# A change to a kernel

A Trainium2 kernel in Tile. Each change is traced through the code before it is run; then its result is given, and at the end why.

## The inputs

From the reference program:

~~~python
D_MODEL = 1024
BATCH = 1
SEQ = 1024
DEPTH = 1
DEC_BATCH = 8
DEC_SEQ = 1
PAST_LEN = 2048
PAGE_SIZE = 128
D_MIX = D_MODEL
D_RWKV = D_MIX // 2
D_ATTN = D_MIX - D_RWKV
HEAD_DIM = 64
H_RWKV = D_RWKV // HEAD_DIM
N_Q_HEADS = D_ATTN // HEAD_DIM
N_KV_HEADS = max(1, N_Q_HEADS // 4)
GQA_GROUP = N_Q_HEADS // N_KV_HEADS
D_KV = N_KV_HEADS * HEAD_DIM
D_DECAY_LORA = 32
D_AAA_LORA = 32
D_GATE_LORA = 96
D_SHIFT = 3 * D_RWKV + D_DECAY_LORA + D_AAA_LORA + D_GATE_LORA
D_IN_PROJ = D_SHIFT + D_ATTN + 2 * D_KV
WINDOW = 128
ATTN_BLOCK = 128
ROPE_DIM = HEAD_DIM // 4
ROPE_THETA = 500000.0
ATTN_SCALE = HEAD_DIM ** -0.5
D_FF = 4 * D_MODEL
RMS_EPS = 1e-6
LNX_EPS = 64e-5
NEG_INF = -1e30
kernel_name = 'hymba_rwkv7_swa_sink_decode_step'
_first_inputs = setup_inputs
~~~

The reference program's inputs, by name, type and shape:

~~~text
x_prompt: float32 [1, 1024, 1024]
x_sample: float32 [8, 1, 1024]
state_wkv: float32 [1, 8, 8, 64, 64]
state_shift: float32 [1, 8, 1, 1696]
cache_k_win: float32 [1, 8, 128, 2, 64]
cache_v_win: float32 [1, 8, 128, 2, 64]
norm_mix_w: float32 [1, 1024]
w_in: float32 [1, 1024, 2464]
mu_shift: float32 [1, 1696]
w0: float32 [1, 512]
w_decay_up: float32 [1, 32, 512]
a0: float32 [1, 512]
w_a_up: float32 [1, 32, 512]
w_g_up: float32 [1, 96, 512]
k_k: float32 [1, 512]
k_a: float32 [1, 512]
r_k: float32 [1, 8, 64]
ln_x_w: float32 [1, 512]
ln_x_b: float32 [1, 512]
q_norm_w: float32 [1, 64]
k_norm_w: float32 [1, 64]
sinks: float32 [1, 8]
w_out: float32 [1, 1024, 1024]
norm_ffn_w: float32 [1, 1024]
w_ffn_up: float32 [1, 1024, 4096]
w_ffn_down: float32 [1, 4096, 1024]
~~~

## The kernel

This version passes the check below. Parts that the changes do not touch are left out, as marked.

~~~python
import math
from contextlib import ExitStack
import numpy as np
import concourse.bacc as bacc
import concourse.bass as bass
import concourse.tile as tile
from concourse import mybir
from concourse.bass_utils import run_bass_kernel_spmd
F32 = mybir.dt.float32
F32R = mybir.dt.float32r
ALU = mybir.AluOpType
AF = mybir.ActivationFunctionType
AX = mybir.AxisListType
MUL, ADD, SUB, MAX, POW = ALU.mult, ALU.add, ALU.subtract, ALU.max, ALU.pow
NT = 1032
NP = 1024
NS = 8
QS = [(0, 256), (256, 256), (512, 256), (768, 264)]
OC = [(0, 512), (512, 256), (768, 264)]
WR, WH, SM = 4, 3, 3
CW = math.exp(-0.5)
RMS_EPS = 1e-6
LNX_EPS = 64e-5
NEG = -1e30
CST = {}
def _consts():
    parts, off = [], 0
    def add(name, a):
        nonlocal off
        a = np.asarray(a, np.float32)
        b = np.zeros((128, a.shape[1]), np.float32)
        b[: a.shape[0]] = a
        CST[name] = (off, a.shape[1])
        parts.append(b)
        off += a.shape[1]
# ... lines 36 to 59 left out
    for pt in range(128):
# ... lines 61 to 63 left out
def _rope_tables():
    inv = (500000.0 ** (-np.arange(8) * 0.125)).astype(np.float32)
    pos = np.concatenate([np.arange(NP), np.full(NS, 2048)]).astype(np.float32)
    ang = (inv[:, None] * pos[None]).astype(np.float32).astype(np.float64)
    c = np.ones((128, NT), np.float32)
    s = np.zeros((128, NT), np.float32)
    for r in range(128):
        if r % 64 < 16:
            c[r] = np.cos(ang[r % 8])
            s[r] = np.sin(ang[r % 8])
    return np.stack([c, s], 1)
PF = {}
def layout(inp):
# ... lines 77 to 80 left out
    def tiles(w):
        K, F = w.shape
        return w.reshape(2, K // 256, 128, F // 128, 128).transpose(3, 0, 2, 1, 4)
# ... lines 84 to 96 left out
    def add(name, v, rows=128):
        v = v.reshape(-1, rows)
        b = np.ones((v.shape[0], 128), np.float32)
        b[:, :rows] = v
        PF[name] = sum(c.shape[0] for c in cols)
        cols.append(b)
# ... lines 103 to 116 left out
    d["sinks_s"] = np.tile(g["sinks"][0], 8)[:, None]
# ... lines 118 to 122 left out
    def bhx(v):
        return np.broadcast_to(v.reshape(v.shape[0], 8, 1, 64), (8, 8, 2, 64)).reshape(128, 64)
    def half(v):
        return np.broadcast_to(v.reshape(v.shape[0], 8, 2, 32), (8, 8, 2, 32)).reshape(128, 32)
# ... lines 127 to 138 left out
OUTS = {
# ... lines 140 to 149 left out
def build(tc, A, stop=None):
    nc = tc.nc
    V, S, G, T, SP = nc.vector, nc.scalar, nc.gpsimd, nc.tensor, nc.sync
    PSUM = bass.MemoryType.PSUM
    es = ExitStack()
    def pool(name, side=None, space=None):
        kw = dict(reuse_waits="tile") if space is None else dict(space=space)
        if side:
            kw["side"] = side
        return tc.tile_pool(name=name, bufs=1, **kw)
    def act(out, in_, func=AF.Copy, **kw):
        S.activation(out=out, in_=in_, func=func, **kw)
    def tt(e, out, a, b, op):
        e.tensor_tensor(out=out, in0=a, in1=b, op=op)
    def ts(e, out, a, s1, op0, s2=None, op1=None):
        if op1 is None:
            e.tensor_scalar(out=out, in0=a, scalar1=s1, scalar2=None, op0=op0)
        else:
            e.tensor_scalar(out=out, in0=a, scalar1=s1, scalar2=s2, op0=op0, op1=op1)
    def stt(out, a, s, b, op0, op1):
        V.scalar_tensor_tensor(out=out, in0=a, scalar=s, in1=b, op0=op0, op1=op1)
    def mm(out, lhsT, rhs, start=True, stop=True):
        T.matmul(out, lhsT, rhs, start=start, stop=stop)
    def red(out, in_, op):
        V.tensor_reduce(out=out, in_=in_, op=op, axis=AX.X)
    def bc(ap, shape):
        return ap.to_broadcast(shape)
    PS = {}
    def psum_phase(name, bufs):
        if PS:
            PS["cm"].__exit__(None, None, None)
        cm = pool(name, space=PSUM)
        PS.update(cm=cm, p=cm.__enter__(), b=bufs)
    def pt(shape, tag, name):
        return PS["p"].tile(shape, F32, tag=tag, bufs=PS["b"][tag], name=name)
    def run(*streams):
        live = [(iter(gens), [], width) for gens, width in streams]
        while live:
            for st in list(live):
                src, active, width = st
                while len(active) < width:
                    g = next(src, None)
                    if g is None:
                        break
                    active.insert(0, g)
                for g in list(active):
                    if next(g, active) is active:
                        active.remove(g)
                if not active and len(active) < width:
                    g = next(src, None)
                    if g is None:
                        live.remove(st)
                    else:
                        active.append(g)
    const = es.enter_context(pool("const", "left"))
    dram = es.enter_context(pool("dram", space=bass.MemoryType.DRAM))
    wp = es.enter_context(pool("w", "left"))
    rwc = es.enter_context(pool("rwc", "right"))
    zone = ExitStack()
    hp = zone.enter_context(pool("h", "left"))
    ap_ = zone.enter_context(pool("attn", "left"))
    rws = ExitStack()
    xsp = rws.enter_context(pool("xs", "right"))
    rp = rws.enter_context(pool("rw", "right"))
    rf = rws.enter_context(pool("rwf", "right"))
    psum_phase("psA", {"d": 3, "a": 2, "z": 1, "c": 1, "y": 1})
    XT = {}
    def load_x(c):
        c0, n = QS[c]
        xt = hp.tile([128, 8, n], F32, tag="xt", bufs=1, name="xt")
        for k in range(0, 8, 2):
            SP.dma_start(xt[:, k:k + 2, :], A["xT"][:, k:k + 2, c0:c0 + n])
        XT[c] = xt
    load_x(0)
    ncst = sum(n for _, n in CST.values())
    cst = const.tile([128, ncst], F32, name="cst")
    SP.dma_start(cst, A["cst"])
    C = {k: cst[:, o:o + n] for k, (o, n) in CST.items()}
    ident = C["ident"]
    npf = PF["n"]
    pf = const.tile([128, npf], F32, name="pf")
    SP.dma_start(pf, A["pf"])
    def par(n, i=0):
        return pf[:, PF[n] + i:PF[n] + i + 1]
    pm = const.tile([128, 1], F32, name="pm")
    G.memset(pm, -0.5)
    mixd = dram.tile([128, 8, NT], F32, name="mixd")
    zscr = dram.tile([3, 8, 512], F32, name="zscr")
    lop = [0, 1, 1]
    def load_half(src, M=128):
        raw = wp.tile([128, 4, M], F32, tag="wr", bufs=WR, name="wraw")
        SP.dma_start(raw, src)
        hi = wp.tile([128, 4, M], F32R, tag="wh", bufs=WH, name="whi")
        act(hi, raw)
        lo = wp.tile([128, 4, M], F32R, tag="wl", bufs=WH, name="wlo")
        lop[0] += 1
        tt(G if lop[1] and lop[0] % 3 == 0 else V, lo, raw, hi.bitcast(F32), SUB)
        return hi, lo
    def mm3(ps, w, xh, xl):
        for k in range(8):
            hi, lo = w[k // 4]
            j = k % 4
            mm(ps, hi[:, j, :], xh[:, k, :], start=(k == 0), stop=False)
            mm(ps, hi[:, j, :], xl[:, k, :], start=False, stop=False)
            mm(ps, lo[:, j, :], xh[:, k, :], start=False, stop=(k == 7))
    def split(hi, lo, src, e=None):
        act(hi, src)
        tt(e or V, lo, src, hi.bitcast(F32), SUB)
    def rms_bcast(pl, ssq, n, name):
        nb = (n + 127) // 128
        pr = pt([128, nb], "d", "ps_" + name)
        for b in range(nb):
            mm(pr[:, b:b + 1], ssq[:, 128 * b:128 * b + 128], C["ones"])
        rs = pl.tile([128, 4], F32, tag="rs", bufs=2, name="rs_" + name)[:, :nb]
        ts(V, rs, pr, 1.0 / 1024, MUL, RMS_EPS, ADD)
        tt(G, rs, rs, bc(pm, [128, nb]), POW)
        pb = pt([128, n], "d", "pb_" + name)
        for b in range(nb):
            w = min(128, n - 128 * b)
            mm(pb[:, 128 * b:128 * b + w], bc(rs[:, b:b + 1], [128, 128]), ident[:, :w])
        return pb
    HH = [None, None]
    def hprep(c):
        c0, n = QS[c]
        if c not in XT:
            load_x(c)
        xt = XT[c]
        e = V if c == 0 else G
        ssq = hp.tile([128, 384], F32, tag="ssq", bufs=1, name="ssq")
        if n % 128:
            G.memset(ssq[:, n:384], 1.0)
        for k in range(8):
            if k == 0:
                act(ssq[:, :n], xt[:, k, :], AF.Square)
            else:
                sq = hp.tile([128, n], F32, tag="hf", bufs=3, name="sq")
                act(sq, xt[:, k, :], AF.Square)
                tt(e, ssq[:, :n], ssq[:, :n], sq, ADD)
        yield
        pb = rms_bcast(hp, ssq, n, f"m{c}")
        hi = hp.tile([128, 8, n], F32R, tag="hh", bufs=1, name="hh")
        lo = hp.tile([128, 8, n], F32R, tag="hl", bufs=1, name="hl")
        for k in range(8):
            hf = hp.tile([128, n], F32, tag="hf", bufs=3, name="hf")
            stt(hf, xt[:, k, :], par("norm_mix_w", k), pb, MUL, MUL)
            split(hi[:, k, :], lo[:, k, :], hf, G if k % 2 else V)
        HH[:] = [hi, lo]
        if c < 3:
            load_x(c + 1)
    def dense(src, M, c, consumer):
        n = QS[c][1]
        w = [load_half(src[i], M) for i in range(2)]
        ps = pt([M, n], "d", "ps_d")
        mm3(ps, w, *HH)
        r = consumer(c, n, ps)
        if r is not None:
            yield from r
        yield
    dv = rwc.tile([128, 14 + 4 * 6], F32, name="dv")
# ... lines 309 to 316 left out
    fp = rwc.tile([128, 4, 4], F32, name="fp")
# ... lines 318 to 326 left out
    wdec = rwc.tile([33, 512], F32, name="wdec")
    SP.dma_start(wdec, A["w_dec"])
    wga = rwc.tile([128, 512], F32, name="wga")
    SP.dma_start(wga, A["w_ga"])
    ssf = rwc.tile([128, 2, 8], F32, name="ssf")
    SP.dma_start(ssf, A["ssf"])
    ps9 = rwc.tile([128, 20, 9], F32, name="ps9")
    G.memset(ps9[:, 19, :], 0.0)
    mixs = rwc.tile([128, 8, 8], F32, name="mixs")
    pcol = rwc.tile([128, 14, 2], F32, name="pcol")
    qs = rwc.tile([128, 4, 8], F32, name="qs")
    qb = rwc.tile([128, 8, 8], F32, name="qb")
    G.memset(qb, 0.0)
    krs = rwc.tile([128, 8], F32, name="krs")
    sinks = rwc.tile([128, 8], F32, name="sinks")
    sinks_s = rwc.tile([64, 1], F32, name="sinks_s")
    SP.dma_start(sinks, A["sinks"])
    SP.dma_start(sinks_s, A["sinks_s"])
    def p9(i, P, rows, o):
        G.tensor_copy(ps9[:rows, i, 0:8], P[:rows, o:o + 8])
        G.tensor_copy(ps9[:rows, i, 8:9], P[:rows, o - 1:o])
    def shifted(rows, mui, dst_fn, i9):
        def consumer(c, n, ps):
            P = hp.tile([128, 1 + n], F32, tag="P", bufs=2, name="P")[:rows]
# ... lines 351 to 356 left out
            a = hp.tile([128, n], F32, tag="Pa", bufs=1, name="Pa")[:rows]
# ... lines 358 to 363 left out
    TW, GL, XQ = {}, {}, {}
    def lora(c):
        n = QS[c][1]
        tw = TW[c] = rwc.tile([33, n], F32, tag="tw", bufs=2, name="tw")
        gl = GL[c] = rwc.tile([128, n], F32, tag="gl", bufs=2, name="gl")
        G.memset(tw[32:33, :], 1.0)
        def dst(t, j, rows):
            def f(c, n, P, a, mu):
                m = min(n, 256)
                stt(t[:rows, :m], P[:, :m], mu, a[:, :m], MUL, ADD)
                if m < n:
                    stt(t[:rows, m:], ssf[:rows, j, :], mu, a[:, m:], MUL, ADD)
                if j == 0:
                    act(t[0:32, :], t[0:32, :], AF.Tanh)
                else:
                    act(t[0:96, :], t[0:96, :], AF.Tanh, scale=0.5)
                    ts(G, t[0:96, :], t[0:96, :], 0.5, MUL, 0.5, ADD)
            return f
        yield dense(A["w_wl"], 32, c, shifted(32, 0, dst(tw, 0, 32), 19))
        yield dense(A["w_in"][0], 128, c, shifted(128, 1, dst(gl, 1, 128), 18))
    def pair_tiles(c):
        yield from lora(c)
        xq = XQ[c] = xsp.tile([128, 12, 256], F32, tag="xq", bufs=2, name="xq")
        for p in range(4):
            for j in range(3):
                def dst(c, n, P, a, mu, j=j, p=p):
                    stt(xq[:, 3 * p + j, :], P[:, 0:256], mu, a[:, 0:256], MUL, ADD)
                yield dense(A["w_in"][1 + 3 * p + j], 128, c, shifted(128, 2 + 4 * j + p, dst, 4 * j + p))
    def ctile(name, bufs=2):
        return ap_.tile([128, 264], F32, tag=name, bufs=bufs, name=name)
    def head_rs(sq, n, name):
        nb = n // 128
        pr = pt([128, 3, 2], "d", "ps_" + name)
        for b in range(nb):
            mm(pr[:, b, :], sq[:, 128 * b:128 * b + 128], C["sel2"])
        rs = ap_.tile([128, 3, 2], F32, tag="hrs", bufs=2, name="hrs")
        ts(V, rs[:, :nb], pr[:, :nb], 1.0 / 64, MUL, RMS_EPS, ADD)
        if n % 128:
            mm(pr[:8, nb, :], sq[:, 128 * nb:128 * nb + 8], C["sel2"])
            G.memset(rs[:, nb, :], 1.0)
            ts(V, rs[:8, nb, :], pr[:8, nb, :], 1.0 / 64, MUL, RMS_EPS, ADD)
            nb += 1
        tt(G, rs[:, :nb], rs[:, :nb], bc(pm.unsqueeze(2), [128, nb, 2]), POW)
        return rs
    def bcast_rs(pb, rs, n):
        nb = (n + 127) // 128
        rep = ap_.tile([128, 3, 2, 64], F32, tag="rep", bufs=1, name="rep")
        V.tensor_copy(rep[:, :nb], bc(rs[:, :nb, :].unsqueeze(3), [128, nb, 2, 64]))
        for b in range(nb):
            w = min(128, n - 128 * b)
            mm(pb[:, 128 * b:128 * b + w], rep[:w, b].rearrange("p a b -> p (a b)"), ident[:w, :w])
    RT = {}
    def rope(out, xin, c, n):
        t1 = ctile("t1", 1)
        tt(G, t1[:, :n], xin, RT[c][:, 0, :n], MUL)
        ps = pt([128, n], "d", "ps_rope")
        mm(ps, C["rope"], xin)
        tt(V, out, ps, RT[c][:, 1, :n], MUL)
        tt(V, out, out, t1[:, :n], ADD)
    KR, KS, VT, QT = {}, {}, {}, {}
    def kcons(c, n, ps):
        c0 = QS[c][0]
        RT[c] = ap_.tile([128, 2, n], F32, tag="ropet", bufs=1, name="ropet")
        SP.dma_start(RT[c], A["ropet"][:, :, c0:c0 + n])
        sq, kw = ctile("qsq"), ctile("qw")
        act(sq[:, :n], ps, AF.Square)
        act(kw[:, :n], ps)
        if c == 3:
            p9(16, kw, 128, 256)
        kr = KR[c] = ap_.tile([128, 128 + n], F32, tag="kr", bufs=2, name="kr")
        ks = KS[c] = ap_.tile([128, 384], F32, tag="ks", bufs=2, name="ks")
        if c:
            G.tensor_copy(kr[:, 0:128], KR[c - 1][:, 256:384])
            G.tensor_copy(ks[:, 0:128], KS[c - 1][:, 256:384])
        yield
        rs = head_rs(sq, n, "krs")
        yield
        pb = pt([128, n], "d", "pb_k")
        bcast_rs(pb, rs, n)
        stt(kw[:, :n], kw[:, :n], par("k_w"), pb, MUL, MUL)
        yield
        rope(kr[:, 128:128 + n], kw[:, :n], c, n)
        act(ks[64:128, 128:384], kr[0:64, 128:384])
        act(ks[0:64, 128:384], kr[64:128, 128:384])
        if c == 3:
            G.tensor_copy(krs, kr[:, 384:392])
    def vcons(c, n, ps):
        vw = ctile("qw")
        act(vw[:, :n], ps)
        if c == 3:
            p9(17, vw, 128, 256)
        vt = VT[c] = ap_.tile([128, 2, 128], F32, tag="vt", bufs=3, name="vt")
        yield
        pv = pt([128, 2, 128], "d", "ps_v")
        for b in range(2):
            T.transpose(pv[:, b, :], vw[:, 128 * b:128 * b + 128], ident)
        V.tensor_copy(vt, pv)
    def qcons(qt):
        def consumer(c, n, ps):
            qr = ap_.tile([128, n], F32, tag=f"qr{qt}", bufs=1, name="qr")
            rs8 = ap_.tile([128, 2, 2], F32, tag=f"rs8{qt}", bufs=1, name="rs8")
            QT[qt] = qr, rs8
            sq, qw = ctile("qsq"), ctile("qw")
            act(sq[:, :n], ps, AF.Square)
            act(qw[:, :n], ps, AF.Copy, scale=par("q_w"))
            yield
            rope(qr, qw[:, :n], c, n)
            rs = head_rs(sq, n, "qrs")
            ts(G, rs8, rs[:, :2, :], 0.125, MUL, 0.0, ADD)
            if c == 3:
                yield
                rep = ap_.tile([128, 2, 64], F32, tag="reps", bufs=1, name="reps")
                V.tensor_copy(rep[:8], bc(rs[:8, 2, :].unsqueeze(2), [8, 2, 64]))
                pb = pt([128, 8], "d", "pb_q")
                mm(pb, rep[:8].rearrange("p a b -> p (a b)"), ident[:8, :8])
                tt(V, qs[:, qt, :], qr[:, 256:264], pb, MUL)
                for x in range(2):
                    o = 64 * (qt // 2)
                    G.tensor_copy(qb[o:o + 64, :, 2 * qt + x], qs[64 * x:64 * x + 64, qt, :])
        return consumer
    def kvq_tiles(c):
        yield dense(A["w_in"][17], 128, c, kcons)
        yield dense(A["w_in"][18], 128, c, vcons)
        for qt in range(4):
            yield dense(A["w_in"][13 + qt], 128, c, qcons(qt))
    def attn(c, qt):
        qr, rs8 = QT[qt]
        kv = qt // 2
        st = ap_.tile([128, 6, 2, 2], F32, tag="st", bufs=3, name="st")
        sms = []
        for x in range(2):
            src = (KR if x == kv else KS)[c]
            ps = pt([128, 2, 256], "d", "ps_s")
            for j in range(2):
                o = 128 if c == 0 and j == 0 else 0
                mm(ps[:, j, o:], qr[64 * x:64 * x + 64, 128 * j:128 * j + 128],
                   src[64 * x:64 * x + 64, 128 * j + o:128 * j + 256])
            sm = ap_.tile([128, 2, 256], F32, tag="sm", bufs=SM, name="sm")
            if c == 0:
                G.memset(sm[:, 0, :128], NEG)
                tt(V, sm[:, 0, 128:], ps[:, 0, 128:], C["amask"][:, 128:], ADD)
                tt(V, sm[:, 1, :], ps[:, 1, :], C["amask"], ADD)
            else:
                tt(V, sm, ps, bc(C["amask"].unsqueeze(1), [128, 2, 256]), ADD)
            red(st[:, 0, x, :], sm, MAX)
            sms.append(sm)
        yield
        sk = bc(sinks[:, 2 * qt:2 * qt + 2].unsqueeze(2), [128, 2, 2])
        r8 = rs8.rearrange("p n x -> p x n")
        tt(V, st[:, 0], st[:, 0], r8, MUL)
        tt(V, st[:, 0], st[:, 0], sk, MAX)
        ts(V, st[:, 1], st[:, 0], -1.0, MUL)
        tt(V, st[:, 2], sk, st[:, 0], SUB)
        act(st[:, 3], st[:, 2], AF.Exp)
        for x in range(2):
            for j in range(2):
                act(sms[x][:, j, :], sms[x][:, j, :], AF.Exp, scale=rs8[:, j, x:x + 1],
                    bias=st[:, 1, x, j:j + 1], accum_out=st[:, 4, x, j:j + 1])
        tt(V, st[:, 4], st[:, 4], st[:, 3], ADD)
        V.reciprocal(out=st[:, 5], in_=st[:, 4])
        for x in range(2):
            for j in range(2):
                ts(V, sms[x][:, j, :], sms[x][:, j, :], st[:, 5, x, j:j + 1], MUL)
        pTs = []
        for x in range(2):
            yield
            pp = pt([128, 2, 2, 128], "d", "ps_pt")
            pT = ap_.tile([128, 2, 2, 128], F32, tag="pT", bufs=2, name="pT")
            for j in range(2):
                for b in range(2):
                    if c + j + b > 0:
                        T.transpose(pp[:, j, b, :], sms[x][:, j, 128 * b:128 * b + 128], ident)
            if c == 0:
                act(pT[:, 0, 1, :], pp[:, 0, 1, :])
                act(pT[:, 1], pp[:, 1])
            else:
                act(pT, pp)
            pTs.append(pT)
        yield
        po = pt([128, 2, 128], "d", "ps_o")
        for x in range(2):
            for j in range(2):
                bs = [b for b in range(2) if c + j + b > 0]
                for b in bs:
                    jb = j + b - 1
                    vt = VT[c][:, jb] if jb >= 0 else VT[c - 1][:, 1]
                    mm(po[64 * x:64 * x + 64, j, :], vt[:, 64 * kv:64 * kv + 64],
                       pTs[x][:, j, b, :], start=(b == bs[0]), stop=(b == 1))
        ot = ap_.tile([128, 256], F32, tag="ot", bufs=1, name="ot")
        V.tensor_copy(ot, po.rearrange("p j t -> p (j t)"))
        SP.dma_start(mixd[:, 4 + qt, 256 * c:256 * c + 256], ot)
    FT = {"t": ([128, 512], 2), "ff": ([128, 2, 512], 1), "E1": ([128, 2, 4, 65], 1), "E2": ([128, 2, 4, 65], 1),
          "bk": ([128, 2, 4, 2, 64], 1), "Ms": ([128, 32, 32], 1), "Xs": ([128, 8, 32], 1), "xt": ([128, 8, 32], 1)}
    BT = {"T11": ([128, 8, 32], 1), "Z1": ([128, 8, 32], 1), "R0": ([128, 2, 64], 2), "Hs": ([128, 2, 64], 2),
          "ym": ([128, 3, 8], 1), "ty": ([128, 512], 2)}
    def ft(tag, name=None):
        pl, (sh, b) = (rf, FT[tag]) if tag in FT else (rp, BT[tag])
        return pl.tile(sh, F32, tag=tag, bufs=b, name=name or tag)
    def rtile(shape, tag):
        return rp.tile(shape, F32, tag=tag, bufs=1, name=tag)
    sets, Hst, hcur = [], [], [0, 0]
    def new_sets():
        for i in range(2):
            e = dict(AT=rtile([128, 2, 2, 4, 128], f"AT{i}"), BK=rtile([128, 2, 4, 128], f"BK{i}"),
                     UV=rtile([128, 2, 4, 2, 64], f"UV{i}"), ar=rtile([128, 2, 4, 2, 64], f"ar{i}"),
                     X=rtile([128, 2, 4, 64], f"X{i}"), bv=rtile([128, 2, 256], f"bv{i}"),
                     sc=rtile([128, 2, 5], f"sc{i}"), rs2=rtile([128, 2, 4], f"rs2{i}"),
                     ms=dram.tile([2, 2, 2, 4, 32, 32], F32, name=f"ms{i}"),
                     xd=dram.tile([2, 8, 4, 2, 2, 4, 32], F32, name=f"xd{i}"))
            G.memset(e["X"], 0.0)
            sets.append(e)
            Hst.append([rtile([128, 2, 64], f"H{i}_{j}") for j in range(2)])
# ... lines 576 to 578 left out
    def front(d):
        q, p0 = d // 2, 2 * (d % 2)
        e = sets[d % 2]
        tw, gl, xq = TW[q], GL[q], XQ[q]
        xr, xk, xv = [xq[:, 3 * p0 + j:3 * p0 + j + 4:3, :] for j in range(3)]
        U = [(u, p0 + u, slice(128 * (p0 + u), 128 * (p0 + u) + 128)) for u in range(2)]
# ... lines 585 to 648 left out
        Ms, Xs = ft("Ms"), ft("Xs")
# ... lines 650 to 657 left out
        BK, UV = e["BK"], e["UV"]
# ... lines 659 to 695 left out
    def back(d):
# ... lines 697 to 721 left out
        H = Hst[dd][hcur[dd] % 2]
# ... lines 723 to 728 left out
        py = pt([128, 2, 2, 2, 64], "y", "py")
        for c in range(4):
# ... lines 731 to 763 left out
            H = Hn
# ... lines 765 to 781 left out
        yield
        pyT = pt([128, 2, 2, 128], "z", "pyT")
        for u in range(2):
            for b in range(2):
                i = 4 * u + 2 * b
                T.transpose(pyT[:, u, b, :], yc[:, i:i + 2, :].rearrange("p h i -> p (h i)"), ident)
        o1 = ft("ty", "o1").rearrange("p (u t) -> p u t", u=2)
        b4 = lambda t: t.rearrange("p (b e t) -> p b e t", b=2, e=2)
        for u in range(2):
            lw = par("ln_x_w", p0 + u)
            stt(o1[0:64, u], pyT[0:64, u].rearrange("p b t -> p (b t)"), lw[0:64], bv[0:64, u], MUL, ADD)
            for e_ in range(2):
                stt(b4(o1[:, u])[64:128, :, e_], pyT[64:128, u, :, 64 - 64 * e_:128 - 64 * e_], lw[64:128],
                    b4(bv[:, u])[64:128, :, e_], MUL, ADD)
        yield
        pg = pt([128, 2, 256], "z", "pg")
        for u in range(2):
            p = p0 + u
            mm(pg[:, u], wga[0:96, 128 * p:128 * p + 128], GL[q][0:96, 0:256])
        for u in range(2):
            stt(o1[:, u], o1[:, u], par("ln_x_b", p0 + u), pg[:, u], ADD, MUL)
        SP.dma_start(mixd[:, p0:p0 + 2, t0:t0 + 256], o1)
    def rwkv(q):
        run(([front(2 * q)], 1))
        run(([front(2 * q + 1)], 1), ([back(2 * q)], 1))
        run(([back(2 * q + 1)], 1))
    def tails(sp):
        SP.dma_start(A["o_kws"][:, 0:127, :], A["ck"][:, 1:128, :])
        SP.dma_start(A["o_vws"][:, 0:127, :], A["cv"][:, 1:128, :])
        SP.dma_start(A["o_vwp"], VT[3][:, 1, :])
        kwt = sp.tile([128, 2, 128], F32, tag="p9t", bufs=1, name="kwt")
        ps = pt([128, 2, 128], "d", "ps_kw")
        T.transpose(ps[:, 0, :], KR[3][:, 256:384], ident)
        T.transpose(ps[:8, 1, :], krs, ident)
        V.tensor_copy(kwt[:, 0, :], ps[:, 0, :])
        V.tensor_copy(kwt[:8, 1, :], ps[:8, 1, :])
        SP.dma_start(A["o_kwp"], kwt[:, 0, :])
        SP.dma_start(A["o_kws"][:, 127, :], kwt[:8, 1, :])
    def decode(sp):
        kc = sp.tile([128, 8, 128], F32, tag="big", bufs=2, name="kc")
        vc = sp.tile([128, 8, 128], F32, tag="big", bufs=2, name="vc")
        SP.dma_start(kc[:, :, 0:127], A["ck_f"][:, :, 1:128])
        SP.dma_start(vc[0:127, :, :], A["cv_t"][1:128, :, :])
        G.tensor_copy(kc[:, :, 127], krs)
        ps = pt([9, 2, 128], "d", "ps_t9kv")
        for j in range(2):
            mm(ps[:, j, :], ps9[:, 16 + j, :], ident)
        kv9 = sp.tile([9, 2, 128], F32, name="kv9")
        V.tensor_copy(kv9, ps)
        SP.dma_start(A["o_vws"][:, 127, :], kv9[0:8, 1, :])
        vd = dram.tile([8, 128], F32, name="vd")
        SP.dma_start(vd, kv9[0:8, 1, :])
        SP.dma_start(vc[127:128, :, :], vd.unsqueeze(0))
        pss = pt([128, 64], "d", "ps_ss")
        for b in range(8):
            mm(pss[:, 8 * b:8 * b + 8], kc[:, b, :], qb[:, b, :])
        ss = sp.tile([128, 64], F32, name="ss")
        V.tensor_copy(ss, pss)
        psT = pt([64, 128], "d", "ps_sT")
        T.transpose(psT, ss, ident)
        sst = sp.tile([64, 8], F32, name="sst")
        red(sst[:, 0:1], psT, MAX)
        ts(V, sst[:, 0:1], sst[:, 0:1], 0.125, MUL)
        tt(V, sst[:, 0:1], sst[:, 0:1], sinks_s, MAX)
        ts(V, sst[:, 1:2], sst[:, 0:1], -1.0, MUL)
        tt(V, sst[:, 2:3], sinks_s, sst[:, 0:1], SUB)
        act(sst[:, 3:4], sst[:, 2:3], AF.Exp)
        sp_ = sp.tile([64, 128], F32, name="sp_")
        act(sp_, psT, AF.Exp, scale=0.125, bias=sst[:, 1:2], accum_out=sst[:, 4:5])
        tt(V, sst[:, 4:5], sst[:, 4:5], sst[:, 3:4], ADD)
        V.reciprocal(out=sst[:, 5:6], in_=sst[:, 4:5])
        ts(V, sp_, sp_, sst[:, 5:6], MUL)
        psP = pt([128, 64], "d", "ps_sP")
        T.transpose(psP, sp_, ident[:64, :64])
        spT = sp.tile([128, 64], F32, name="spT")
        V.tensor_copy(spT, psP)
        pso = pt([128, 8, 8], "d", "ps_so")
        for b in range(8):
            mm(pso[:, b, :], vc[:, b, :], spT[:, 8 * b:8 * b + 8])
        for kv in range(2):
            for x in range(2):
                V.tensor_copy(mixs[64 * x:64 * x + 64, 4 + 2 * kv:6 + 2 * kv, :],
                              pso[64 * kv:64 * kv + 64, :, 4 * kv + x:4 * kv + 4:2].rearrange("p b q -> p q b"))
    def sample(sp):
        tw, gl = TW[3], GL[3]
        s1 = sp.tile([128, 8, 64], F32, name="s1")
        SP.dma_start(s1, A["sp1"])
        s2 = sp.tile([128, 4, 32], F32, name="s2")
        SP.dma_start(s2, A["sp2"])
        pd = dram.tile([3, 8, 512], F32, name="pd")
        for j in (0, 1, 2, 4):
            p9t = sp.tile([9, 4, 128], F32, tag="p9t", bufs=1, name="p9t")
            i0 = 0 if j < 4 else 2
            ps = pt([9, 4, 128], "d", "ps_9")
            for i in range(i0, 4):
                mm(ps[:, i, :], ps9[:, 4 * j + i, :], ident)
            V.tensor_copy(p9t[:, i0:4, :], ps[:, i0:4, :])
            if j < 4:
                segs = [(0, 4, 0, 128, 512 * j)]
                SP.dma_start(pd[j], p9t[0:8].rearrange("b i f -> b (i f)"))
            else:
                segs = [(3, 1, 0, 32, 1536), (2, 1, 96, 128, 1568), (2, 1, 0, 96, 1600)]
            for i, n, a, b, o in segs:
                w = (b - a) * n
                SP.dma_start(A["o_shs"][:, o:o + w], p9t[0:8, i:i + n, a:b])
                SP.dma_start(A["o_shp"][:, o:o + w], p9t[8:9, i:i + n, a:b])
            yield
        sl = slice(256, 264)
        for j, (l, r) in enumerate([(tw[0:33, sl], wdec), (gl[96:128, sl], wga[96:128, :]), (gl[0:96, sl], wga[0:96, :])]):
            zt = sp.tile([9, 512], F32, tag="p9t", bufs=1, name="zt")[0:8]
            ps = pt([8, 512], "d", "ps_z")
            mm(ps, l, r)
            V.tensor_copy(zt, ps)
            SP.dma_start(zscr[j], zt)
            yield
        def rep(src, name):
            t = sp.tile([128, 64], F32, name=name)
            SP.dma_start(t, bc(src.rearrange("b (h f) -> (b h) f", f=64).unsqueeze(1), [64, 2, 64]))
            return t
        def hlf(src, name):
            t = sp.tile([128, 32], F32, name=name)
            SP.dma_start(t, src.rearrange("b (g f) -> (b g) f", f=32))
            return t
        r, k, z, a = rep(pd[0], "s_r"), rep(pd[1], "s_k"), rep(zscr[0], "s_z"), rep(zscr[1], "s_a")
        v, g = hlf(pd[2], "s_v"), hlf(zscr[2], "s_g")
        W = G
        def mixin(x, mu, prev):
            tt(W, prev, prev, x, SUB)
            tt(W, prev, prev, mu, MUL)
            tt(W, x, x, prev, ADD)
        mixin(r, s1[:, 0, :], s1[:, 2, :])
        mixin(k, s1[:, 1, :], s1[:, 3, :])
        mixin(v, s2[:, 0, :], s2[:, 1, :])
        yield
        act(z, z, AF.Tanh, scale=0.5)
        ts(V, z, z, 0.5 * CW, MUL, 0.5 * CW, ADD)
        act(z, z, AF.Exp, scale=-1.0)
        tt(W, a, a, s1[:, 7, :], ADD)
        act(a, a, AF.Tanh, scale=0.5)
        ts(V, a, a, 0.5, MUL, 0.5, ADD)
        kk = sp.tile([128, 64], F32, name="s_kk")
        tt(W, kk, k, s1[:, 4, :], MUL)
        q2 = sp.tile([128, 64], F32, name="s_q2")
        tt(W, q2, kk, kk, MUL)
        sc = sp.tile([128, 8], F32, name="s_sc")
# ... lines 927 to 930 left out
        kn = sp.tile([128, 64], F32, name="s_kn")
# ... lines 932 to 935 left out
        bvec = sp.tile([128, 64], F32, name="s_b")
        tt(W, bvec, kk, a, MUL)
        ts(V, kk, kk, -1.0, MUL)
        tt(W, q2, r, kn, MUL)
        tt(W, q2, q2, s1[:, 6, :], MUL)
        red(sc[:, 1:2], q2, ADD)
        yield
        sa = sp.tile([128, 32], F32, name="s_sa")
        y = sp.tile([128, 32], F32, name="s_y")
        IB = 4
        ov = lambda t: bc(t.unsqueeze(1), [128, IB, 64])
        oi = lambda t: bc(t.unsqueeze(2), [128, IB, 64])
        for hf in range(2):
            St = sp.tile([128, 16, 64], F32, tag="big", bufs=2, name="St")
            SP.dma_start(St.rearrange("p i j -> p (i j)"), A["state"][:, 1024 * hf:1024 * hf + 1024])
            for i in range(0, 16, IB):
                sl_ = slice(16 * hf + i, 16 * hf + i + IB)
                t3 = lambda: sp.tile([128, IB, 64], F32, tag="t3", bufs=3, name="s_t3")
                w1, w2, w3, w4 = t3(), t3(), t3(), t3()
                Sb = St[:, i:i + IB, :]
                tt(W, w1, Sb, ov(kk), MUL)
                red(sa[:, sl_], w1, ADD)
                tt(W, Sb, Sb, ov(z), MUL)
                tt(W, w2, oi(sa[:, sl_]), ov(bvec), MUL)
                tt(W, Sb, Sb, w2, ADD)
                tt(W, w3, oi(v[:, sl_]), ov(kn), MUL)
                tt(W, Sb, Sb, w3, ADD)
                tt(V, w4, Sb, ov(r), MUL)
                red(y[:, sl_], w4, ADD)
                yield
            SP.dma_start(A["o_wkvs"][:, 1024 * hf:1024 * hf + 1024], St.rearrange("p i j -> p (i j)"))
        red(sc[:, 2:3], y, ADD)
        ps = pt([128, 1], "d", "ps_m")
        mm(ps, C["pair2"], sc[:, 2:3])
        ts(V, sc[:, 3:4], ps, 1.0 / 64, MUL)
        ts(V, y, y, sc[:, 3:4], SUB)
        y2 = sp.tile([128, 32], F32, name="s_y2")
        tt(V, y2, y, y, MUL)
        red(sc[:, 4:5], y2, ADD)
        yield
        ps = pt([128, 1], "d", "ps_v2")
        mm(ps, C["pair2"], sc[:, 4:5])
        ts(V, sc[:, 5:6], ps, 1.0 / 64, MUL, LNX_EPS, ADD)
        tt(G, sc[:, 5:6], sc[:, 5:6], pm, POW)
        stt(y, y, sc[:, 5:6], s2[:, 2, :], MUL, MUL)
        tt(V, y, y, s2[:, 3, :], ADD)
        stt(y, v, sc[:, 1:2], y, MUL, ADD)
        tt(V, y, y, g, MUL)
        yield
        ps = pt([32, 128], "d", "ps_ys")
        T.transpose(ps, y, ident)
        pv = ps.rearrange("i (b k h x) -> i b k h x", b=8, k=4, h=2)
        for h in range(2):
            for x in range(2):
                o = 64 * h + 32 * x
                V.tensor_copy(mixs[o:o + 32, 0:4, :], pv[:, :, :, h, x].rearrange("i b k -> i k b"))
    run(([hprep(0)], 1))
    for c in range(4):
        run((pair_tiles(c), 1))
        if c == 0:
            new_sets()
        rwkv(c)
        run((kvq_tiles(c), 3))
        at = (attn(c, qt) for qt in range(4))
        if c < 3:
            run(([hprep(c + 1)], 1), (at, 2))
        else:
            run((at, 2))
    zt_ = ExitStack()
    sp = zt_.enter_context(pool("tl", "left"))
    tails(sp)
    zt_.close()
    zone.close()
    rws.close()
    bm = es.enter_context(pool("bm", "left"))
    ap2 = es.enter_context(pool("act", "left"))
    sps = ExitStack()
    sp = sps.enter_context(pool("smp", "right"))
    def mr_t(n, name):
        return bm.tile([128, 512], F32, tag="mr", bufs=3, name=name)[:, :n]
    ah, al, x1 = [], [], []
    for c, (c0, n) in enumerate(OC):
        ah.append(ap2.tile([128, 8, n], F32R, name=f"ah{c}"))
        al.append(ap2.tile([128, 8, n], F32R, name=f"al{c}"))
        x1.append(ap2.tile([128, 8, n], F32, name=f"x1_{c}"))
    def out_proj(c):
        c0, n = OC[c]
        mh, ml = ah[c], al[c]
        for k in range(8):
            mr = mr_t(n, "mr")
            m = min(n, NP - c0)
            SP.dma_start(mr[:, :m], mixd[:, k, c0:c0 + m])
            if m < n:
                G.tensor_copy(mr[:, m:], mixs[:, k, :])
            split(mh[:, k, :], ml[:, k, :], mr)
        xc = x1[c]
        SP.dma_start(xc, A["xT"][:, :, c0:c0 + n])
        ssq = bm.tile([128, 512], F32, tag="ssq", bufs=1, name="ssq2")
        if n % 128:
            G.memset(ssq[:, n:384], 1.0)
        yield
        for m in range(8):
            w = [load_half(A["w_out"][m, i]) for i in range(2)]
            ps = pt([128, n], "d", "ps_d")
            mm3(ps, w, mh, ml)
            tt(V, xc[:, m, :], ps, xc[:, m, :], ADD)
            if m == 0:
                act(ssq[:, :n], xc[:, m, :], AF.Square)
            else:
                s_ = bm.tile([128, 512], F32, tag="sqt", bufs=1, name="sqt")[:, :n]
                act(s_, xc[:, m, :], AF.Square)
                tt(V, ssq[:, :n], ssq[:, :n], s_, ADD)
            yield
        pb = rms_bcast(bm, ssq, n, f"f{c}")
        for k in range(8):
            hf = mr_t(n, "hf2")
            stt(hf, xc[:, k, :], par("norm_ffn_w", k), pb, MUL, MUL)
            split(ah[c][:, k, :], al[c][:, k, :], hf)
    decode(sp)
    run(([out_proj(0), out_proj(1)], 1), ([sample(sp)], 1))
    sps.close()
    lop[1] = 0
    if stop == "mix":
        for kt in range(8):
            SP.dma_start(A["o_y"][:, kt, 0:NP], mixd[:, kt, 0:NP])
        SP.dma_start(A["o_y"][:, :, NP:NT], mixs)
        PS["cm"].__exit__(None, None, None)
        es.close()
        return
    psum_phase("psC", {"d": 8})
    run(([out_proj(2)], 1))
    up = es.enter_context(pool("ffn", "right"))
    for g in range(8):
        us = []
        for f in range(4):
            w = [load_half(A["w_up"][4 * g + f, i]) for i in range(2)]
            uh = up.tile([128, NT], F32R, tag="uh", bufs=5, name="uh")
            ul = up.tile([128, NT], F32R, tag="ul", bufs=5, name="ul")
            for c, (c0, n) in enumerate(OC):
                ps = pt([128, n], "d", "ps_u")
                mm3(ps, w, ah[c], al[c])
                r_ = up.tile([128, 512], F32, tag="r", bufs=2, name="r_")[:, :n]
                act(r_, ps, AF.Relu)
                u_ = up.tile([128, 512], F32, tag="u", bufs=2, name="u_")[:, :n]
                stt(u_, ps, 0.0, r_, MAX, MUL)
                split(uh[:, c0:c0 + n], ul[:, c0:c0 + n], u_)
            us.append((uh, ul))
        for m in range(8):
            hi, lo = load_half(A["w_down"][g, m])
            for c, (c0, n) in enumerate(OC):
                ps = pt([128, n], "d", "ps_dn")
                for f in range(4):
                    uh, ul = us[f]
                    mm(ps, hi[:, f, :], uh[:, c0:c0 + n], start=(f == 0), stop=False)
                    mm(ps, hi[:, f, :], ul[:, c0:c0 + n], start=False, stop=False)
                    mm(ps, lo[:, f, :], uh[:, c0:c0 + n], start=False, stop=(f == 3))
                tt(V, x1[c][:, m, :], ps, x1[c][:, m, :], ADD)
                if g == 7:
                    SP.dma_start(A["o_y"][:, m, c0:c0 + n], x1[c][:, m, :])
    PS["cm"].__exit__(None, None, None)
    es.close()
def make(arrays, stop=None):
    nc = bacc.Bacc("TRN2", target_bir_lowering=False, num_devices=1)
    A = {}
    for n, a in arrays.items():
        A[n] = nc.dram_tensor("in_" + n, a.shape, F32, kind="ExternalInput").ap()
    for n, s in OUTS.items():
        A[n] = nc.dram_tensor(n, s, F32, kind="ExternalOutput").ap()
    with tile.TileContext(nc, schedule_with_timeline_sim=True) as tc:
        build(tc, A, stop)
    return nc
# ... lines 1107 to 1122 left out
def kernel(**inputs):
    arrays = layout(inputs)
    nc = make(arrays)
    res = run_bass_kernel_spmd(nc, [{"in_" + n: a for n, a in arrays.items()}], core_ids=[0])
    return collect(res.results[0])
~~~

## The check

Each version is built for the chip and then run in the instruction-level simulator with its race detector on. The run must end, and the outputs must be finite and agree with the reference within bounds. A version can fail by a data race, a semaphore race, a deadlock, NaN or inf, wrong values, a read of memory that it has not written, or a refusal by the build. The simulator fills memory that was never written with NaN and refuses most reads of bytes that still belong to an earlier tile. Tile gives a tile its slot at its first write; tiles of one tag take their slots in the order in which the code first writes them, while other ready work may be reordered; a deadlock over slots is found when the kernel is built.

## Change 1, to the kernel above

~~~diff
--- before.py
+++ after.py
@@ -212,7 +212,7 @@
     xsp = rws.enter_context(pool("xs", "right"))
     rp = rws.enter_context(pool("rw", "right"))
     rf = rws.enter_context(pool("rwf", "right"))
-    psum_phase("psA", {"d": 3, "a": 2, "z": 1, "c": 1, "y": 1})
+    psum_phase("psA", {"d": 2, "e": 1, "a": 2, "z": 1, "c": 1, "y": 1})
     XT = {}
     def load_x(c):
         c0, n = QS[c]
@@ -257,13 +257,13 @@
         tt(e or V, lo, src, hi.bitcast(F32), SUB)
     def rms_bcast(pl, ssq, n, name):
         nb = (n + 127) // 128
-        pr = pt([128, nb], "d", "ps_" + name)
+        pr = pt([128, nb], "e", "ps_" + name)
         for b in range(nb):
             mm(pr[:, b:b + 1], ssq[:, 128 * b:128 * b + 128], C["ones"])
         rs = pl.tile([128, 4], F32, tag="rs", bufs=2, name="rs_" + name)[:, :nb]
         ts(V, rs, pr, 1.0 / 1024, MUL, RMS_EPS, ADD)
         tt(G, rs, rs, bc(pm, [128, nb]), POW)
-        pb = pt([128, n], "d", "pb_" + name)
+        pb = pt([128, n], "e", "pb_" + name)
         for b in range(nb):
             w = min(128, n - 128 * b)
             mm(pb[:, 128 * b:128 * b + w], bc(rs[:, b:b + 1], [128, 128]), ident[:, :w])
@@ -393,7 +393,7 @@
         return ap_.tile([128, 264], F32, tag=name, bufs=bufs, name=name)
     def head_rs(sq, n, name):
         nb = n // 128
-        pr = pt([128, 3, 2], "d", "ps_" + name)
+        pr = pt([128, 3, 2], "e", "ps_" + name)
         for b in range(nb):
             mm(pr[:, b, :], sq[:, 128 * b:128 * b + 128], C["sel2"])
         rs = ap_.tile([128, 3, 2], F32, tag="hrs", bufs=2, name="hrs")
@@ -416,7 +416,7 @@
     def rope(out, xin, c, n):
         t1 = ctile("t1", 1)
         tt(G, t1[:, :n], xin, RT[c][:, 0, :n], MUL)
-        ps = pt([128, n], "d", "ps_rope")
+        ps = pt([128, n], "e", "ps_rope")
         mm(ps, C["rope"], xin)
         tt(V, out, ps, RT[c][:, 1, :n], MUL)
         tt(V, out, out, t1[:, :n], ADD)
@@ -438,7 +438,7 @@
         yield
         rs = head_rs(sq, n, "krs")
         yield
-        pb = pt([128, n], "d", "pb_k")
+        pb = pt([128, n], "e", "pb_k")
         bcast_rs(pb, rs, n)
         stt(kw[:, :n], kw[:, :n], par("k_w"), pb, MUL, MUL)
         yield
@@ -454,7 +454,7 @@
             p9(17, vw, 128, 256)
         vt = VT[c] = ap_.tile([128, 2, 128], F32, tag="vt", bufs=3, name="vt")
         yield
-        pv = pt([128, 2, 128], "d", "ps_v")
+        pv = pt([128, 2, 128], "e", "ps_v")
         for b in range(2):
             T.transpose(pv[:, b, :], vw[:, 128 * b:128 * b + 128], ident)
         V.tensor_copy(vt, pv)
@@ -474,7 +474,7 @@
                 yield
                 rep = ap_.tile([128, 2, 64], F32, tag="reps", bufs=1, name="reps")
                 V.tensor_copy(rep[:8], bc(rs[:8, 2, :].unsqueeze(2), [8, 2, 64]))
-                pb = pt([128, 8], "d", "pb_q")
+                pb = pt([128, 8], "e", "pb_q")
                 mm(pb, rep[:8].rearrange("p a b -> p (a b)"), ident[:8, :8])
                 tt(V, qs[:, qt, :], qr[:, 256:264], pb, MUL)
                 for x in range(2):
@@ -493,7 +493,7 @@
         sms = []
         for x in range(2):
             src = (KR if x == kv else KS)[c]
-            ps = pt([128, 2, 256], "d", "ps_s")
+            ps = pt([128, 2, 256], "e", "ps_s")
             for j in range(2):
                 o = 128 if c == 0 and j == 0 else 0
                 mm(ps[:, j, o:], qr[64 * x:64 * x + 64, 128 * j:128 * j + 128],
@@ -527,7 +527,7 @@
         pTs = []
         for x in range(2):
             yield
-            pp = pt([128, 2, 2, 128], "d", "ps_pt")
+            pp = pt([128, 2, 2, 128], "e", "ps_pt")
             pT = ap_.tile([128, 2, 2, 128], F32, tag="pT", bufs=2, name="pT")
             for j in range(2):
                 for b in range(2):
@@ -540,7 +540,7 @@
                 act(pT, pp)
             pTs.append(pT)
         yield
-        po = pt([128, 2, 128], "d", "ps_o")
+        po = pt([128, 2, 128], "e", "ps_o")
         for x in range(2):
             for j in range(2):
                 bs = [b for b in range(2) if c + j + b > 0]
@@ -810,7 +810,7 @@
         SP.dma_start(A["o_vws"][:, 0:127, :], A["cv"][:, 1:128, :])
         SP.dma_start(A["o_vwp"], VT[3][:, 1, :])
         kwt = sp.tile([128, 2, 128], F32, tag="p9t", bufs=1, name="kwt")
-        ps = pt([128, 2, 128], "d", "ps_kw")
+        ps = pt([128, 2, 128], "e", "ps_kw")
         T.transpose(ps[:, 0, :], KR[3][:, 256:384], ident)
         T.transpose(ps[:8, 1, :], krs, ident)
         V.tensor_copy(kwt[:, 0, :], ps[:, 0, :])
@@ -823,7 +823,7 @@
         SP.dma_start(kc[:, :, 0:127], A["ck_f"][:, :, 1:128])
         SP.dma_start(vc[0:127, :, :], A["cv_t"][1:128, :, :])
         G.tensor_copy(kc[:, :, 127], krs)
-        ps = pt([9, 2, 128], "d", "ps_t9kv")
+        ps = pt([9, 2, 128], "e", "ps_t9kv")
         for j in range(2):
             mm(ps[:, j, :], ps9[:, 16 + j, :], ident)
         kv9 = sp.tile([9, 2, 128], F32, name="kv9")
@@ -832,12 +832,12 @@
         vd = dram.tile([8, 128], F32, name="vd")
         SP.dma_start(vd, kv9[0:8, 1, :])
         SP.dma_start(vc[127:128, :, :], vd.unsqueeze(0))
-        pss = pt([128, 64], "d", "ps_ss")
+        pss = pt([128, 64], "e", "ps_ss")
         for b in range(8):
             mm(pss[:, 8 * b:8 * b + 8], kc[:, b, :], qb[:, b, :])
         ss = sp.tile([128, 64], F32, name="ss")
         V.tensor_copy(ss, pss)
-        psT = pt([64, 128], "d", "ps_sT")
+        psT = pt([64, 128], "e", "ps_sT")
         T.transpose(psT, ss, ident)
         sst = sp.tile([64, 8], F32, name="sst")
         red(sst[:, 0:1], psT, MAX)
@@ -851,11 +851,11 @@
         tt(V, sst[:, 4:5], sst[:, 4:5], sst[:, 3:4], ADD)
         V.reciprocal(out=sst[:, 5:6], in_=sst[:, 4:5])
         ts(V, sp_, sp_, sst[:, 5:6], MUL)
-        psP = pt([128, 64], "d", "ps_sP")
+        psP = pt([128, 64], "e", "ps_sP")
         T.transpose(psP, sp_, ident[:64, :64])
         spT = sp.tile([128, 64], F32, name="spT")
         V.tensor_copy(spT, psP)
-        pso = pt([128, 8, 8], "d", "ps_so")
+        pso = pt([128, 8, 8], "e", "ps_so")
         for b in range(8):
             mm(pso[:, b, :], vc[:, b, :], spT[:, 8 * b:8 * b + 8])
         for kv in range(2):
@@ -872,7 +872,7 @@
         for j in (0, 1, 2, 4):
             p9t = sp.tile([9, 4, 128], F32, tag="p9t", bufs=1, name="p9t")
             i0 = 0 if j < 4 else 2
-            ps = pt([9, 4, 128], "d", "ps_9")
+            ps = pt([9, 4, 128], "e", "ps_9")
             for i in range(i0, 4):
                 mm(ps[:, i, :], ps9[:, 4 * j + i, :], ident)
             V.tensor_copy(p9t[:, i0:4, :], ps[:, i0:4, :])
@@ -889,7 +889,7 @@
         sl = slice(256, 264)
         for j, (l, r) in enumerate([(tw[0:33, sl], wdec), (gl[96:128, sl], wga[96:128, :]), (gl[0:96, sl], wga[0:96, :])]):
             zt = sp.tile([9, 512], F32, tag="p9t", bufs=1, name="zt")[0:8]
-            ps = pt([8, 512], "d", "ps_z")
+            ps = pt([8, 512], "e", "ps_z")
             mm(ps, l, r)
             V.tensor_copy(zt, ps)
             SP.dma_start(zscr[j], zt)
@@ -965,7 +965,7 @@
                 yield
             SP.dma_start(A["o_wkvs"][:, 1024 * hf:1024 * hf + 1024], St.rearrange("p i j -> p (i j)"))
         red(sc[:, 2:3], y, ADD)
-        ps = pt([128, 1], "d", "ps_m")
+        ps = pt([128, 1], "e", "ps_m")
         mm(ps, C["pair2"], sc[:, 2:3])
         ts(V, sc[:, 3:4], ps, 1.0 / 64, MUL)
         ts(V, y, y, sc[:, 3:4], SUB)
@@ -973,7 +973,7 @@
         tt(V, y2, y, y, MUL)
         red(sc[:, 4:5], y2, ADD)
         yield
-        ps = pt([128, 1], "d", "ps_v2")
+        ps = pt([128, 1], "e", "ps_v2")
         mm(ps, C["pair2"], sc[:, 4:5])
         ts(V, sc[:, 5:6], ps, 1.0 / 64, MUL, LNX_EPS, ADD)
         tt(G, sc[:, 5:6], sc[:, 5:6], pm, POW)
@@ -982,25 +982,26 @@
         stt(y, v, sc[:, 1:2], y, MUL, ADD)
         tt(V, y, y, g, MUL)
         yield
-        ps = pt([32, 128], "d", "ps_ys")
+        ps = pt([32, 128], "e", "ps_ys")
         T.transpose(ps, y, ident)
         pv = ps.rearrange("i (b k h x) -> i b k h x", b=8, k=4, h=2)
         for h in range(2):
             for x in range(2):
                 o = 64 * h + 32 * x
                 V.tensor_copy(mixs[o:o + 32, 0:4, :], pv[:, :, :, h, x].rearrange("i b k -> i k b"))
-    run(([hprep(0)], 1))
+    def rw_tiles(c):
+        yield hprep(c)
+        yield from pair_tiles(c)
+    run((rw_tiles(0), 1))
+    new_sets()
     for c in range(4):
-        run((pair_tiles(c), 1))
-        if c == 0:
-            new_sets()
         rwkv(c)
         run((kvq_tiles(c), 3))
         at = (attn(c, qt) for qt in range(4))
         if c < 3:
-            run(([hprep(c + 1)], 1), (at, 2))
+            run((rw_tiles(c + 1), 1), (at, 1))
         else:
-            run((at, 2))
+            run((at, 1))
     zt_ = ExitStack()
     sp = zt_.enter_context(pool("tl", "left"))
     tails(sp)
@@ -1062,7 +1063,7 @@
         PS["cm"].__exit__(None, None, None)
         es.close()
         return
-    psum_phase("psC", {"d": 8})
+    psum_phase("psC", {"d": 6, "e": 2})
     run(([out_proj(2)], 1))
     up = es.enter_context(pool("ffn", "right"))
     for g in range(8):
~~~

### Trace

**Step 1. Hunks, in order.**
- `psum_phase("psA", ...)`: tag `d` goes from 3 banks to 2; new tag `e` has 1; `a` 2, `z` 1, `c` 1 and `y` 1 stay.
- `rms_bcast`: `pr` and `pb` move from `d` to `e`.
- `head_rs`, `rope`, `kcons` (`pb_k`), `vcons` (`ps_v`), `qcons` (`pb_q`): same move.
- `attn`: `ps_s`, `ps_pt`, `ps_o` to `e`.
- `tails`, `decode`, `sample`: every printed tile to `e`. The `ps` of `dense` and `out_proj` stay in `d`.
- Driver: new `rw_tiles` yields `hprep(c)`, then the tiles of `pair_tiles(c)`. `pair_tiles(c+1)` now runs beside `attn(c)`, whose width falls from 2 to 1; `new_sets()` follows the first run.
- `psC`: `{"d": 8}` becomes `{"d": 6, "e": 2}`.

**Step 2. Bank count and tile sizes.** psA: 2+1+2+1+1+1 = 8. psC: 6+2 = 8. The Trainium skill gives 8 banks of 2 KiB per partition. The largest `e` tiles, `ps_s` [128,2,256], `ps_pt` [128,2,2,128] and `ps_z` [8,512] among them, have 512 fp32, exactly one bank each. psC callers use only `ps_d`, `ps_u`, `ps_dn` (`d`) and `rms_bcast` (`e`), so no tag is missing from either dictionary. It fits.

**Step 3. With one `e` slot, does any code need two live `e` tiles?** In `rms_bcast`, `pr` is last read by `ts(V, rs, pr, ...)`. `pb` is first written by `mm(pb..., bc(rs...), ...)`, which depends on that `ts`. `pb` is then read by eight `stt` lines with no yield in between. In `head_rs`, n=264, three groups are written and two `ts` reads follow, with no other `e` tile between. `pb_k` is written by `bcast_rs` and read by the next `stt`. `rope` writes `ps`, then `tt(V, out, ps, ...)` reads it. `qcons` calls `rope` first, `head_rs` next, and `pb_q` after both have been read. In `decode`, `psT` is read by `red` and by `act(sp_, psT, ...)`, both before `psP`'s transpose, which depends on `sp_`; `pso` follows the copy of `psP`. In `sample` every `ps` is copied or consumed before the next yield, `ps_ys` by four copies. None is held across a yield, so no generator can insert an `e` tile inside another's lifetime.

**Step 4. Can the `e` order and the SBUF rings make a cycle in `kvq_tiles`, width 3?** `run` inserts newest first, so trip 1 is Q0, V, K. Q0 takes `qw` slot 1, V slot 2, and K's `kw` wants slot 1 again. Slot 1 is freed by Q0's `rope` in trip 2, the first `e` tile of the group, which needs no `kw`. It needs `RT[c]`, which `kcons` sets in trip 1. K's `ps` is the third `d` tile over two slots; it needs Q0's `ps` released, and both readers are `act` lines in Q0's first step. `e` order in trip 2: Q0 rope, Q0 `head_rs`, `ps_v`, K `krs`. Trip 3 has `pb_k`.

In trip 4 for c<3, Q2 and Q1 enter: Q2's `qw` takes V's slot, free after the `ps_v` transposes. Q1's takes `kw`'s slot, which K's `rope` frees; that is the next `e` tile and does not depend on Q1. The two waiting `d` tiles hold no `e` slot. For c=3, Q0 has one more step, so Q1 enters in trip 4 and Q2 in trip 5, after K's rope. `hrs` has 2 slots: Q0 and K take them, and Q1 reuses Q0's after `pb_q`'s `rep` copy. Every wait points backward in the order.

**Step 5. The new interleave, c=0.** Trip 1: `hprep(1)` squares; `attn(0,0)` writes `ps_s` twice, each read by `tt` into an `sm`. Trip 2: `hprep(1)` does `pr`, `pb`, then hi and lo; attn does softmax. Trip 3: `hprep` is removed, `next(src)` runs `lora(1)` and returns the first dense; attn does the first `pp`. Trip 4: the dense uses `mm3(ps, w, *HH)`, with `HH` read at that moment. `HH[:] = [hi, lo]` was set in trip 2, so the values are chunk 1's.

Does `pb` hold the only `e` slot behind something that needs `e`? Its `stt` needs `hf` (3 slots), and `split` needs `hh` and `hl` (1 slot), freed by chunk 0's kvq matmuls. Those wait on `d` tiles whose consumers wait only on earlier `e` tiles (step 4). No cycle.

**Step 6. Attention rings at width 1.** `sm` has 3 slots: qt=0 takes 1 and 2; qt=1 takes 3 and 1. Slot 1 is freed by qt=0's first `pp` transposes, earlier `e` tiles. `pT` has 2 slots, freed by qt=0's `po` matmuls, also earlier. `st` has 3. Fewer are live than with width 2. The last group, c=3, runs `attn` alone with the same order.

**Step 7. Does moving `pair_tiles(c+1)` change what other code reads?** `rwkv(c)` precedes it in both versions, and `rwkv(c+1)` follows. `tw`, `gl` and `xq` have 2 slots; chunk 2 reuses chunk 0's, whose `front` and `back` are earlier in the code. `attn(c)` reads `QT`, `KR`, `KS`, `VT[c-1]`, `VT[c]`; `pair_tiles` writes none in the printed lines, and KR and VT are next written in `kvq_tiles(c+1)`. The generator `at` reads `c` while the same loop trip is running, so its value is right. `sample` still finds `TW[3]` and `GL[3]`. `new_sets()` still comes after chunk 0's tiles and before `rwkv(0)`.

**Step 8. Written bits and unwritten PSUM.** For c=0, `ps[:, 0, 128:]` is all that is written and read of that half; `pp[:, 0, 0]` is skipped both ways. `pr[:8, nb]` is written before its read. Groups in one bank finish before the next start; the Trainium skill says that `first_mm` clears bits over the bank's written quadrants, not data. In `po` the x halves lie in different quadrants, and each j group runs to its stop. Sharing a slot in time adds no second open group.

**Step 9. The tail.** `out_proj(0)` and `out_proj(1)` use `d`, one tile per step, and `rms_bcast` in one step without a yield; `sample` uses `e` only. `e` tiles of the two streams alternate whole. `decode` precedes both and has no yield.

**Step 10. Left-out lines.** The printed lines do not show whether `front` and `back` use tag `d`; if they held three such tiles at once, two banks would not do. The printed part of `back` uses `z` and `y`. The consumer in `shifted` is also partly unseen.

**Step 11. Forecast.** No fault is found. The riskiest new access is the single `e` bank under `hprep`'s `pb` while `attn` and the dense tiles interleave. It closes because `stt(hf, xt[:, k, :], par("norm_mix_w", k), pb, MUL, MUL)` drains `pb` before any yield, and all its waits point to earlier work. The remaining doubt is `d` shrinking to 2 in the unseen lines. A pass is expected.

Verdict before the run: it passes the check (chance of passing: 87 in 100).

### Result

The version passed the check.

## Why change 1 passed

A near version deadlocked:

~~~text
DeadlockException: Deadlock detected!
Tile sm_2118 (needed by I-2119, InstMemset from kernel.py::503) is waiting for a slot of tag 'sm' (without tag= or offset=, a tile's tag is its name) of pool 'attn' (bufs=3); all of that tag's slots are held by sm_2093, sm_2101, sm_2110.
Tile xt_2166 (needed by I-2167, InstDMACopy from kernel.py::221) is waiting for a slot of tag 'xt' (without tag= or offset=, a tile's tag is its name) of pool 'h' (bufs=1); all of that tag's slots are held by xt_197.
[cut]
~~~

From that version to this one:

~~~diff
--- before.py
+++ after.py
@@ -1000,7 +1000,7 @@
         at = (attn(c, qt) for qt in range(4))
         if c < 3:
-            run((rw_tiles(c + 1), 1), (at, 2))
+            run((rw_tiles(c + 1), 1), (at, 1))
         else:
-            run((at, 2))
+            run((at, 1))
     zt_ = ExitStack()
     sp = zt_.enter_context(pool("tl", "left"))
~~~

The riskiest place is `attn`: `ps_s` sits in the only `e` bank and is drained by `tt` into an `sm` tile, and there are 3 `sm` slots (`SM` is 3). With `(at, 2)`, `run` steps two generators per trip. The first trip therefore needs four `sm` tiles before either generator reaches `ps_pt`, whose transposes begin to free one.

The near version's message matches: `sm_2118`, needed by an `InstMemset` (the `G.memset(sm[:, 0, :128], NEG)` of chunk 0), waits while `sm_2093`, `sm_2101` and `sm_2110` hold all three slots. The fourth `ps_s` cannot be drained, so it likely keeps `e`; the printed part of the message does not name that tile. `ps_pt` comes later in tag `e`, so the `sm` slots are never freed. `xt_2166` likely waits because `hprep`'s `stt` lines, which read `xt_197` with `pb`, need `e` too.

With `(at, 1)`, one generator runs to its end before the next starts. The second takes the third slot and then the first one, which the earlier generator's first `ps_pt` transposes release. Those are earlier `e` tiles, so this wait does not point forward. The rule, from the setting and the message: tiles of one tag get slots in code order, and a slot is reused only after release. In the kernel before the change, width 2 was safe because `d` had 3 banks, so an undrained `ps_s` left banks for `ps_pt`.

On a chip. No chip run of this version is shown, and a pass in the simulator leaves that open.

The trace in hindsight. The forecast was right, and step 6 decided it: at width 1 the reused `sm` slot is freed by "qt=0's first `pp` transposes, earlier `e` tiles".

Three details are false. Step 5, "Trip 3: `hprep` is removed, `next(src)` runs `lora(1)`" and "Trip 4: the dense uses": `hprep` has one yield, so it ends in trip 2 and `lora(1)` starts there; the dense first runs in trip 3. `HH` is still set first. Step 3, "three groups are written and two `ts` reads follow": for n=264 two groups are written, the first `ts` reads them, then the third group and the second `ts` follow. Step 4, "Every wait points backward in the order": K's `kw`, written in trip 1, waits for Q0's `rope` in trip 2, and for c<3 Q1's `qw` waits for K's `rope`, which the code writes after it in trip 4; these waits point forward but close no cycle, since neither `rope` depends on the tile that waits.

Step 10 rested on left-out lines; the pass settles for this build that two `d` banks suffice.

To carry over. When PSUM tiles are moved to a tag with one bank and generators are interleaved, count the SBUF tiles that all live generators need to drain that bank before the first of them reaches the bank tile that frees one, and compare with the slots.
